# Decoder layer step with sparse paged attention, convolution, pooling and feed-forward

A Trainium2 kernel in Tile, and a series of changes to it. Each change is traced through the code, then its result is given.

`Kernel.run` is a build-time scheduler: each part of the layer is a Python generator that emits instructions and yields the modelled time at which it wants to go on, and `run` picks the task of lowest priority number whose time has come. A first `run` normalises the input, projects it with weights split into `hi` and `lo` halves and compresses the first two cached batches; a second does the attention, and a third the output projection and feed-forward part. TensorE accumulates in PSUM banks handed out by `bank_of` or `bank` and returned by `give`, ScalarE and VectorE empty them, and paged cache blocks are gathered by DMA into `stream` and `unit` tiles. Tile adds the semaphores and gives each tile a slot of its tag, so a later tile of a full tag waits until every access to an earlier one is done.

## The kernel

This version passes the check below. Parts that the changes do not touch are left out, as marked.

~~~python
from contextlib import ExitStack
import concourse.bass as bass
import concourse.tile as tile
from concourse import mybir
from concourse._compat import with_exitstack
F32 = mybir.dt.float32
F32R = mybir.dt.float32r
BF16 = mybir.dt.bfloat16
I32 = mybir.dt.int32
AF = mybir.ActivationFunctionType
OP = mybir.AluOpType
AX = mybir.AxisListType
PSUM = bass.MemoryType.PSUM
DRAM = bass.MemoryType.DRAM
P = 128
D = 1024
KT = D // P
SEQ = 1024
NB = 8
NT = 8
NS = NB * NT
T = SEQ + NS
CHUNKS = [(0, 384), (384, 384), (768, 320)]
HID = 2816
NH = HID // P
PAGES = 32
NPOOL = 320
PAST = 4096
NCMP = 255
NCMPP = 63
NEG = -1e30
FORCE = 1e4
EPS = 1e-6
ORDER = ["q0", "q1", "q2", "q3", "ks", "kw", "kc", "vc", "cg0", "ch0", "bg0", "cg1", "ch1", "bg1", "p0", "p1"]
OUT_SHAPES = {
    "yT": (P, KT, T),
    "kcvcT": (P, 2, T),
    "kskwT": (P, 2, T),
    "vtok": (9, P, 256),
    "winKV": (NB, P, 4, 256),
    "convP": (P, 2, 2),
    "convS": (P, 2, NB, 2),
    "poolP": (P, 2, 15),
    "poolS": (P, 2, NB, 15),
}
class Kernel:
    def __init__(self, ctx, tc, ins, outs):
        self.ctx, self.tc, self.nc, self.i, self.o = ctx, tc, tc.nc, ins, outs
        self.ps_ctx = None
        self.t = {"pe": 0.0, "act": 0.0, "dve": 0.0, "pool": 0.0, "dma": 0.0}
        self.table = None
        self.tasks = []
    def use(self, eng, cost, ready=0.0, table=None):
        if table is not None and table != self.table:
            self.table = table
            cost += 1.3
        self.t[eng] = max(self.t[eng], ready) + cost
        return self.t[eng]
    def spawn(self, prio, gen):
        self.tasks.append([prio if callable(prio) else lambda: prio, 0.0, gen])
    def run(self, *tasks):
        for prio, gen in tasks:
            self.spawn(prio, gen)
        while self.tasks:
            now = self.t["pe"]
            task = min((x for x in self.tasks if x[1] <= now), key=lambda x: x[0](), default=None)
            if task is None:
                task = min(self.tasks, key=lambda x: x[1])
                self.t["pe"] = task[1]
            try:
                task[1] = next(task[2]) or 0.0
            except StopIteration:
                self.tasks.remove(task)
    def hold(self, test):
        n = 0
        while not test():
            n += 1
            assert n < 100000
            yield self.t["pe"] + 0.25
    def ready(self, tag):
        return min(self.free[tag]) if self.free[tag] else self.t["pe"] + 0.25
    def take(self, tag):
        f = self.free[tag]
        f.remove(min(f))
        return self.bank(tag)
    def give(self, tag, t):
        self.free[tag].append(t)
    def bank_of(self, tag):
        while not self.free[tag] or min(self.free[tag]) > self.t["pe"]:
            yield self.ready(tag)
        return self.take(tag)
    def mm(self, out, lhsT, rhs, start, stop):
        n = 1
        for s in rhs.shape[1:]:
            n *= s
        if lhsT.dtype == F32:
            cost = 4 * max(n, 128) / 2400
            if lhsT.shape[-1] <= 64:
                cost *= 0.55 if lhsT.shape[-1] > 32 else 0.27
        else:
            cost = max(n, 256 if lhsT.dtype == F32R and n > 1 else n) / 2400
        self.t["pe"] += cost
        self.nc.tensor.matmul(out, lhsT, rhs, start=start, stop=stop)
    def tr(self, out, in_):
        self.t["pe"] += 0.11
        self.nc.tensor.transpose(out, in_, self.ident)
    def mm3(self, out, a, b, start, stop):
        self.mm(out, a[0], b[0], start, False)
        self.mm(out, a[0], b[1], False, False)
        self.mm(out, a[1], b[0], False, stop)
    def evac(self, out, in_, n, ready=None):
        r = self.t["pe"] if ready is None else ready
        if max(self.t["act"], r) + 0.06 + n * 0.00083 <= max(self.t["dve"], r) + 0.07 + n * 0.00104:
            self.nc.scalar.activation(out, in_, AF.Copy)
            return self.use("act", 0.06 + n * 0.00083, r) + 0.1
        self.nc.vector.tensor_copy(out, in_)
        return self.use("dve", 0.07 + n * 0.00104, r) + 0.1
    def split(self, hi, lo, src, n, ready=0.0, eng=None):
        self.nc.scalar.activation(hi, src, AF.Copy)
        r = self.use("act", 0.09 + n * 0.00084, ready)
        (eng or self.nc.vector).tensor_tensor(lo, src, hi.bitcast(F32), op=OP.subtract)
        return self.use("dve" if eng is None else "pool", n * (0.00107 if eng is None else 0.0023) + 0.06, r) + 0.1
    def bank(self, tag="b"):
        return self.ps.tile([P, 512], F32, name="bank", tag=tag, bufs=self.tags[tag])
    def psum_phase(self, name, tags):
        if self.ps_ctx is not None:
            self.ps_ctx.__exit__(None, None, None)
        self.ps_ctx = self.tc.tile_pool(name=name, bufs=1, space=PSUM, reuse_waits="tile")
        self.ps = self.ps_ctx.__enter__()
        self.tags = tags
        self.free = {k: [0.0] * n for k, n in tags.items()}
    def pool(self, name, side="right", **kw):
        return self.tc.tile_pool(name=name, bufs=1, side=side, reuse_waits="tile", **kw)
    def constants(self):
# ... lines 135 to 137 left out
        self.dram = self.ctx.enter_context(self.tc.tile_pool(name="dram", bufs=1, space=DRAM))
        def load(name, shape, dt=F32):
            t = c.tile(shape, dt, name="c_" + name)
            nc.gpsimd.dma_start(t, i[name])
            return t
        self.pt = c.tile([1, NB * PAGES], I32, name="pt")
        nc.sync.dma_start(self.pt, i["ptab"])
        self.load = load
        ident = c.tile([P, P], F32, name="ident")
# ... lines 147 to 150 left out
        self.ones = c.tile([P, 64], F32, name="ones")
        nc.vector.memset(self.ones, 1.0)
        self.mean_d = c.tile([P, P], F32, name="mean_d")
        nc.vector.memset(self.mean_d, 1.0 / D)
        self.mean_h = c.tile([P, P], F32, name="mean_h")
# ... lines 156 to 158 left out
        self.eps = c.tile([P, 1], F32, name="eps")
# ... lines 160 to 163 left out
    def constants2(self):
        nc, c, load = self.nc, self.c, self.load
        self.bada = load("bada", [P, 6, KT])
        self.norm1 = load("norm1", [P, KT])
        self.norm2 = load("norm2", [P, KT])
        qg = load("qgain", [P, 1])
        self.qgain = c.tile([P, 1], F32, name="qgain_s")
        nc.vector.tensor_scalar(self.qgain, qg, 0.125, None, op0=OP.mult)
        self.convw = load("convw", [P, 2, 3])
        self.convb = load("convb", [P, 2])
        self.poolsc = load("poolsc", [P, 2])
        self.mod = c.tile([P, 6, KT, 9], F32, name="mod")
        self.s1 = c.tile([P, KT, 9], F32, name="s1")
        self.s2 = c.tile([P, KT, 9], F32, name="s2")
    def pool_counts(self):
        nc, c = self.nc, self.c
        with self.pool("ctmp") as tp:
            self.pcnt = c.tile([P, 2, 16], F32, name="pcnt")
            pc = tp.tile([P, 16], F32, name="pc")
            nc.gpsimd.iota(pc, pattern=[[1, 16]], base=1, channel_multiplier=0, allow_small_or_imprecise_dtypes=True)
            pm = tp.tile([P, 2, 16], F32, name="pm")
            for k, wd in enumerate((2, 4, 8, 16)):
                h = slice(64 * (k % 2), 64 * (k % 2) + 64)
                nc.vector.tensor_scalar(pm[h, k // 2], pc[h], float(wd), None, op0=OP.min)
            nc.vector.reciprocal(self.pcnt, pm)
    def constants3(self, c):
        nc = self.nc
        with self.pool("ctmp") as tp:
            z = tp.tile([P, P], F32, name="z")
            nc.gpsimd.memset(z, 0.0)
            def mask(out, n, pattern, base, cm, op):
                m = tp.tile([P, P], F32, name="m", bufs=2)
                nc.gpsimd.affine_select(out=m[:, :n], in_=z[:, :n], compare_op=op, fill=NEG, base=base,
                                        pattern=pattern, channel_multiplier=cm)
                nc.vector.tensor_copy(out, m[:, :n])
            self.m_slc = c.tile([P, SEQ], BF16, name="m_slc")
            nc.vector.memset(self.m_slc, 0.0)
            mask(self.m_slc[:, SEQ - P:], P, [[-1, P]], 0, 1, OP.is_ge)
            self.m_edge = c.tile([P, 5 * P], BF16, name="m_edge")
# ... lines 203 to 205 left out
            self.m_cmp = c.tile([P, 63], BF16, name="m_cmp")
            nc.vector.memset(self.m_cmp, 0.0)
            mask(self.m_cmp[:, 55:], 8, [[-16, 8]], -15, 1, OP.is_ge)
            self.rowok = c.tile([P, 1], F32, name="rowok")
# ... lines 210 to 212 left out
            ti = tp.tile([P, 1], I32, name="ti")
            nc.gpsimd.iota(ti, pattern=[[0, 1]], base=0, channel_multiplier=1)
            t7 = tp.tile([P, 1], I32, name="t7")
            nc.vector.tensor_scalar(t7, ti, 7, None, op0=OP.bitwise_and)
            tv = tp.tile([P, 1], F32, name="tv")
            nc.vector.tensor_copy(tv, t7)
            di = tp.tile([P, P], I32, name="di")
            nc.gpsimd.iota(di, pattern=[[1, P]], base=P, channel_multiplier=-1)
            d7 = tp.tile([P, P], I32, name="d7")
            nc.vector.tensor_scalar(d7, di, 7, None, op0=OP.bitwise_and)
            eq = tp.tile([P, P], F32, name="eq")
            nc.vector.tensor_scalar(eq, d7, 0.0, None, op0=OP.is_equal)
            self.rsum = c.tile([P, P], F32, name="rsum")
# ... lines 226 to 229 left out
            a = tp.tile([P, 4, 64], F32, name="a")
# ... lines 231 to 233 left out
            ge = tp.tile([P, 4, 64], F32, name="ge")
            nc.vector.tensor_scalar(ge, a, 0.0, None, op0=OP.is_ge)
            ok = tp.tile([P, 4, 64], F32, name="ok")
            nc.vector.scalar_tensor_tensor(ok, a, tv[:, 0:1], ge, op0=OP.is_le, op1=OP.mult)
            self.m_new = c.tile([P, 4, 64], F32, name="m_new")
            nc.vector.tensor_scalar(self.m_new, ok, -1.0, 1e30, op0=OP.add, op1=OP.mult)
            w = tp.tile([P, 8], F32, name="w")
            nc.gpsimd.iota(w, pattern=[[1, 8]], base=0, channel_multiplier=0, allow_small_or_imprecise_dtypes=True)
            self.m_win = c.tile([P, 512], BF16, name="m_win")
            nc.vector.memset(self.m_win, 0.0)
            nc.vector.tensor_scalar(self.m_win[:, 0:8], w, tv[:, 0:1], NEG, op0=OP.is_le, op1=OP.mult)
            self.sel = c.tile([P, 4, P], F32, name="sel")
            si = tp.tile([P, 4, 2, 8, 8], F32, name="si")
# ... lines 247 to 251 left out
            hi = tp.tile([P, 8], F32, name="hi")
# ... lines 253 to 255 left out
            hg = tp.tile([P, 8], F32, name="hg")
            nc.vector.tensor_scalar(hg, hi, 0.0, None, op0=OP.is_ge)
            self.hind = c.tile([P, 8], F32, name="hind")
            nc.vector.scalar_tensor_tensor(self.hind, hi, 7.0, hg, op0=OP.is_le, op1=OP.mult)
    def ada_setup(self, pool):
        nc = self.nc
        ct = pool.tile([P, KT, 32], F32, name="ct")
        nc.scalar.dma_start(ct, self.i["cT"])
        self.sc = self.c.tile([P, KT, 32], F32, name="sc")
        nc.scalar.activation(self.sc, ct, AF.Silu)
    def ada_rounds(self, pool, rs, bufs, eng, tag, margin=0.0):
# ... lines 267 to 269 left out
        W = {}
        def load(i):
            if i < len(steps):
# ... lines 273 to 275 left out
                for g in range(4):
                    t = pool.tile([P, KT // 2, P], F32, name="wada", bufs=bufs)
# ... lines 278 to 284 left out
        for i, (x, kh) in enumerate(steps):
# ... lines 286 to 297 left out
            s = pool.tile([P, P], F32, name="ada_s", bufs=2)
# ... lines 299 to 315 left out
    def square_sum(self, pool, ss, x, k, n, ready):
        nc = self.nc
        sq = ss if k == 0 else pool.tile([P, 384], F32, name="n_t", bufs=3)
# ... lines 319 to 324 left out
    def modulate(self, pool, x, c0, n, s, sh, hi, lo, ss, at, tag="b"):
# ... lines 326 to 328 left out
        rs = pool.tile([P, 384], F32, name="n_rs")
# ... lines 330 to 335 left out
        for k in range(KT):
            t = pool.tile([P, 384], F32, name="n_t", bufs=3)
# ... lines 338 to 349 left out
    def norm_load(self, pool, c):
        c0, n = CHUNKS[c]
        x = pool.tile([P, KT, 384], F32, name="x", bufs=2)
        self.nc.scalar.dma_start(x[:, :, :n], self.i["xT"][:, :, c0:c0 + n])
        return x, self.use("dma", n * 4096 / 363e3, self.t["pe"]) + 2.0
    def norm_squares(self, pool, c, x, r):
        n = CHUNKS[c][1]
        ss = pool.tile([P, 384], F32, name="n_ss", bufs=2)
        for k in range(KT):
            r = self.square_sum(pool, ss, x[:, k, :n], k, n, r)
        return ss, r
    def compress_setup(self, pool):
        nc = self.nc
        self.w1 = self.stream_tile()
        w1 = self.w1.rearrange("p a (b m) -> p (a b) m", m=P)
        self.w1 = w1
        nc.sync.dma_start(w1, self.i["w1"].rearrange("p v k m -> p (v k) m"))
        for x in range(2):
            self.compress_load(x)
        yield self.use("dma", 2.9, self.t["pe"]) + 2.5
        acc = yield from self.bank_of("b")
        for kv in range(2):
            for k in range(KT):
                self.mm(acc[:, 2 * kv:2 * kv + 2], w1[:, kv * KT + k, :], self.pe[:, kv, k, :], k == 0, k == KT - 1)
        pa = pool.tile([P, 4], F32, name="pe_a")
        nc.vector.tensor_copy(pa, acc[:, 0:4])
        self.give("b", self.use("dve", 0.1, self.t["pe"]))
        self.pec = self.c.tile([P, 1], F32, name="pec")
        pv = pool.tile([P, 1], F32, name="pe_v")
        nc.vector.tensor_copy(pv[0:64], pa[64:128, 1:2])
        nc.vector.tensor_copy(pv[64:128], pa[0:64, 3:4])
        nc.vector.tensor_tensor(self.pec[0:64], pa[0:64, 0:1], pv[0:64], op=OP.add)
        nc.vector.tensor_tensor(self.pec[64:128], pa[64:128, 2:3], pv[64:128], op=OP.add)
        self.cmp_d = self.dram.tile([NB, P, 2, 256], F32, name="cmp_d")
    def stream_tile(self):
        return self.stream.tile([P, 8, 256], F32, name="stream", bufs=3)
    def unit_tile(self):
        return self.units.tile([P, 8, 256], F32, name="unit", bufs=2)
    def gather(self, dst, name, b, p0, n, share=0):
        nc = self.nc
        E = mybir.EngineType
        for eng, et, a, m in ((nc.sync, E.SP, 0, n - share), (nc.gpsimd, E.Pool, n - share, share)):
            if m:
                _, regs = nc.values_load_multi_w_load_instructions(
                    self.pt[0:1, b * PAGES + p0 + a:b * PAGES + p0 + a + m], engines=[et], min_val=0,
                    max_val=NPOOL - 1, skip_runtime_bounds_check_because="page tables hold page numbers of the pool")
                for j in range(m):
                    eng.dma_start(dst[:, a + j, :], self.i[name][bass.ds(regs[j], 1)].rearrange("n p f -> (n p) f"))
        self.use("pool", share * 1.04, self.t["pe"])
        return self.use("dma", (n - share) * 0.56, self.t["pe"]) + 2.5
    def compress_load(self, i):
        if i < NB * 4 and i not in self.raw:
            t = self.stream_tile()
            self.raw[i] = (t, self.gather(t, "cacheA", i // 4, i % 4 * 8, 8, 3))
    def compress(self, pool, batches, ahead):
        nc = self.nc
        last = batches[-1] * 4 + 3 + ahead
        yield from self.hold(lambda: self.ada_loaded >= 8)
        if self.w1 is None:
            yield from self.compress_setup(pool)
        for b in batches:
            vt = pool.tile([P, 2, 256], F32, name="vt")
            pre = pool.tile([P, 2, 256], F32, name="pre")
            nc.vector.memset(pre[:, :, 255:256], 0.0)
            for half in range(2):
                uv = (yield from self.bank_of("S")).rearrange("p (v n) -> p v n", v=2)
                for q in range(2):
                    i = b * 4 + half * 2 + q
                    self.compress_load(i)
                    t, at = self.raw[i]
                    yield at
                    rv = t.rearrange("p n (v k c) -> p v k n c", v=2, k=KT)
                    for kv in range(2):
                        for k in range(KT):
                            self.mm(uv[:, kv, q * 128:(q + 1) * 128], self.w1[:, kv * KT + k, :], rv[:, kv, k],
                                    k == 0, k == KT - 1)
                    del self.raw[i]
                    if i + 2 <= last:
                        self.compress_load(i + 2)
                src = uv.rearrange("p v (n g c) -> p v g n c", g=2, c=8)
                dst = slice(half * 16, half * 16 + 16)
                for g in range(2):
# ... lines 432 to 436 left out
                    nc.vector.tensor_copy(pg[64:128], src[64:128, 1, g])
                r = max(self.use("act", 0.7, self.t["pe"]), self.use("dve", 0.8, self.t["pe"]))
                self.give("S", r)
            self.spawn(0, self.compress_post(pool, b, vt, pre, r))
    def compress_post(self, pool, b, vt, pre, r):
        nc = self.nc
# ... lines 443 to 447 left out
        for t in self.cmp_tags:
            o.append((yield from self.bank_of(t)))
        for kv in range(2):
            s = slice(64 * kv, 64 * kv + 64)
            for g in range(2):
                self.mm(o[kv][64 * g:64 * g + 64, 0:256], self.w2[s, :], vt[s, g, :], True, True)
        sq = pool.tile([P, 256], F32, name="ksq")
        nc.scalar.activation(sq, o[0][:, 0:256], AF.Square)
        vc = pool.tile([P, 256], F32, name="vcT")
        nc.vector.tensor_copy(vc, o[1][:, 0:256])
        self.use("dve", 0.35, self.t["pe"])
        ko = pool.tile([P, 256], F32, name="ko")
# ... lines 460 to 464 left out
        m = yield from self.bank_of(self.cmp_tags[0])
        self.mm(m[:, 0:256], self.mean_h, sq, True, True)
        for h in range(2):
            self.tr(m[:, 256 + h * P:256 + (h + 1) * P], vc[:, h * P:(h + 1) * P])
        kv = pool.tile([P, 2, 256], F32, name="kvo")
        nc.vector.tensor_copy(kv[:, :, P:2 * P], m[:, 256:512].rearrange("p (h d) -> p h d", h=2))
# ... lines 471 to 481 left out
    def weights(self, pool, srcs, bufs=2, raw_bufs=2, lo_eng=None):
        nc = self.nc
        st = {"l": 0, "s": 0, "g": 0, "raw": {}, "hl": {}}
        def load():
            i = st["l"]
            if i < len(srcs):
                t = pool.tile([P, D], F32, name="w_raw", bufs=raw_bufs)
                nc.sync.dma_start(t, srcs[i])
                st["raw"][i] = (t, self.use("dma", 1.45, self.t["pe"]) + 2.0)
                st["l"] += 1
        def split():
            i = st["s"]
            if i < len(srcs):
                if i >= st["l"]:
                    load()
                t, at = st["raw"].pop(i)
                hi = pool.tile([P, D], F32R, name="w_hi", bufs=bufs)
                lo = pool.tile([P, D], F32R, name="w_lo", bufs=bufs)
                r = self.split(hi, lo, t, D, at, lo_eng)
                v = lambda a: a.rearrange("p (k m) -> p k m", m=P)
                st["hl"][i] = (v(hi), v(lo), r)
                st["s"] += 1
        def get():
            i = st["g"]
            if i >= st["s"]:
                split()
            st["g"] += 1
            return st["hl"].pop(i)
        return load, split, get
    def project(self, w, h, ch, n):
        acc = self.bank()
        for k in range(KT):
            self.mm3(acc[:, :n], (w[0][:, k], w[1][:, k]), (h[ch][0][:, k, :n], h[ch][1][:, k, :n]),
                     k == 0, k == KT - 1)
        return acc[:, :n]
    def token_part(self, pool, h):
        nc = self.nc
        hi = pool.tile([P, KT, 280], F32R, name="wt_hi")
        lo = pool.tile([P, KT, 280], F32R, name="wt_lo")
        for k in range(KT):
            raw = pool.tile([P, 280], F32, name="wt_raw", bufs=3)
            nc.gpsimd.dma_start(raw, self.i["wtok"][:, k])
            r = self.split(hi[:, k], lo[:, k], raw, 280, self.use("dma", 0.45, self.t["pe"]) + 2)
        yield r
        for j in range(9):
            c0 = j * P if j < 8 else T - P
            ch = next(k for k, (a, n) in enumerate(CHUNKS) if a <= c0 and c0 + P <= a + n)
            yield from self.hold(lambda: self.h_done > ch)
            yield max(self.h_at[ch])
            s = slice(c0 - CHUNKS[ch][0], c0 - CHUNKS[ch][0] + P)
            acc = self.bank()
            for k in range(KT):
                self.mm3(acc[:, :280], (h[ch][0][:, k, s], h[ch][1][:, k, s]), (hi[:, k], lo[:, k]),
                         k == 0, k == KT - 1)
            self.evac(self.vt[:, j, 0:256], acc[:, 0:256], 256)
            nc.vector.tensor_copy(self.gates[:, j, :], acc[:, 256:280])
            self.use("dve", 0.1)
            nc.gpsimd.dma_start(self.o["vtok"][j], self.vt[:, j, 0:256])
            yield 0.0
        nc.scalar.activation(self.gates, self.gates, AF.Sigmoid)
        self.use("act", 0.4, table="sigmoid")
    def head_norm(self, pool, out, acc, n, gain, tag="b", done=None):
        nc = self.nc
        sq = pool.tile([P, 384], F32, name="h_sq", bufs=2)
# ... lines 546 to 549 left out
        rs = pool.tile([P, 384], F32, name="h_rs")
# ... lines 551 to 559 left out
    def conv_steps(self, pool, j):
        nc = self.nc
        u = pool.tile([P, 2 + SEQ], F32, name="u")
        us = pool.tile([P, NB, 2 + NT], F32, name="us")
# ... lines 564 to 568 left out
        def cg(ch, acc):
            c0, n = CHUNKS[ch]
            cgs[ch] = pool.tile([P, 384], F32, name="cgs", bufs=3)
            nc.scalar.activation(cgs[ch][:, :n], acc, AF.Copy)
            self.use("act", 0.09 + n * 0.00084, self.t["pe"])
        def ch_(ch, acc):
# ... lines 575 to 577 left out
            y = ys[ch] = pool.tile([P, 384], F32, name="cy", bufs=3)
# ... lines 579 to 590 left out
        def bg(ch, acc):
            c0, n = CHUNKS[ch]
            nc.vector.tensor_tensor(ys[ch][:, :n], ys[ch][:, :n], acc, op=OP.mult)
            self.use("dve", n * 0.00107 + 0.1, self.t["pe"])
            nc.gpsimd.dma_start(self.mix_d[:, 4 + j, c0:c0 + n], ys[ch][:, :n])
        return cg, ch_, bg
    def pooling_steps(self, pool, j):
        nc = self.nc
        pw = pool.tile([P, P], F32, name="pw")
# ... lines 600 to 603 left out
        L = 15 + SEQ
        E = L + NB * 23
        e = pool.tile([P, E], F32, name="pe_x")
# ... lines 607 to 609 left out
        def step(ch, acc):
            c0, n = CHUNKS[ch]
            np_ = min(n, SEQ - c0)
            nc.scalar.activation(e[:, 15 + c0:15 + c0 + np_], acc[:, :np_], AF.Copy)
            if np_ < n:
                nc.scalar.activation(es[:, :, 15:], acc[:, np_:n].rearrange("p (b t) -> p b t", t=NT), AF.Copy)
            r = self.use("act", 0.3 + n * 0.00083, self.t["pe"])
            if ch == 2:
                self.spawn(0, finish(r))
        def finish(r):
            nc.gpsimd.dma_start(self.o["poolP"][:, j], e[:, SEQ:SEQ + 15])
            nc.gpsimd.dma_start(self.o["poolS"][:, j], es[:, :, 8:23])
            s = pool.tile([P, E], F32, name="pe_s")
            s2 = pool.tile([P, E], F32, name="pe_s2")
            def double(dst, src, sh, rows):
                nc.vector.tensor_tensor(dst[rows, sh:], src[rows, sh:], src[rows, :E - sh], op=OP.add)
                nc.vector.tensor_copy(dst[rows, :sh], src[rows, :sh])
                self.use("dve", 1.9, r)
# ... lines 628 to 636 left out
            for g, sg in enumerate((s, s2)):
                r_ = slice(64 * g, 64 * g + 64)
                iw = 1.0 / (2 << (2 * j + g))
                f = pool.tile([P, 16], F32, name="pe_f", bufs=2)
# ... lines 641 to 645 left out
            for c0, n in CHUNKS:
# ... lines 647 to 651 left out
                y = pool.tile([P, 384], F32, name="py")
                nc.scalar.activation(y[:, :n], m[:, :n], AF.Copy, scale=self.poolsc[:, j:j + 1])
                self.use("act", 0.22 + n * 0.001, self.t["pe"])
                nc.gpsimd.dma_start(self.mix_d[:, 6 + j, c0:c0 + n], y[:, :n])
            self.pooled += 1
        return step
    def input_projection(self, h):
        nc = self.nc
        yield from self.hold(lambda: self.ada_done)
        zp_ = self.pool("zout", "left")
        zp = zp_.__enter__()
        self.vt = zp.tile([P, 9, 256], F32, name="vt_")
        self.gates = zp.tile([P, 9, 24], F32, name="gates")
        self.q = zp.tile([P, 4, T], F32, name="q")
        self.zout = zp_
        with self.pool("tok", "left") as tp:
            yield from self.token_part(tp, h)
        order = ["kc", "vc", "cg0", "ch0", "bg0", "cg1", "ch1", "bg1", "p0", "p1", "ks", "kw", "q0", "q1", "q2", "q3"]
        self.ada2 = self.pool("ada2", "left")
        self.ada_pool = self.ada2.__enter__()
        with self.pool("z", "left") as z, self.pool("hn") as hn:
            load, split, get = self.weights(z, [self.i["win"][ORDER.index(n)] for n in order], raw_bufs=2, bufs=2)
            def tiles(names, step):
                for nm in names:
                    w = get()
                    load()
                    for ch, (c0, n) in enumerate(CHUNKS):
                        yield max(w[2], max(self.h_at[ch]))
                        acc = self.project(w, h, ch, n)
                        step(nm, ch, acc, c0, n)
                        if ch == 0:
                            split()
            def kcv(nm, ch, acc, c0, n):
                self.evac(self.kcv[:, nm == "vc", c0:c0 + n], acc, n)
            def qk(nm, ch, acc, c0, n):
                if nm[0] == "q":
                    out, gain, done = self.q[:, int(nm[1]), c0:c0 + n], self.qgain[:, 0:1], None
                else:
                    j = int(nm == "kw")
                    out, gain = self.ksw[:, j, c0:c0 + n], self.kgain[:, 1 + j:2 + j]
                    done = lambda: nc.gpsimd.dma_start(self.o["kskwT"][:, j, c0:c0 + n], out)
                self.spawn(0, self.head_norm(hn, out, acc, n, gain, done=done))
            load()
            load()
            split()
            self.spawn(0.5, self.late_ada())
            yield from tiles(["kc", "vc"], kcv)
            nc.gpsimd.dma_start(self.o["kcvcT"], self.kcv)
            with self.pool("conv") as cv:
                for j in range(2):
                    st = dict(zip(("cg", "ch", "bg"), self.conv_steps(cv, j)))
                    yield from tiles([n + str(j) for n in ("cg", "ch", "bg")],
                                     lambda nm, ch, acc, c0, n: st[nm[:2]](ch, acc))
            with self.pool("pooling") as pl:
                self.pooled = 0
                for j in range(2):
                    step = self.pooling_steps(pl, j)
                    yield from tiles(["p" + str(j)], lambda nm, ch, acc, c0, n: step(ch, acc))
                yield from tiles(["ks", "kw", "q0", "q1", "q2", "q3"], qk)
                yield from self.hold(lambda: self.pooled == 2 and self.heads == 18 and 5 in self.ada_at)
        self.ada2.__exit__(None, None, None)
    def late_ada(self):
        yield from self.ada_rounds(self.ada_pool, range(2, 6), 4, self.nc.sync, "b", 3.0)
    def compress_prompt(self, pool, ap):
        nc = self.nc
        w1 = pool.tile([P, 2, 32, 64], F32, name="w1g")
# ... lines 718 to 722 left out
        for kv in range(2):
            t = pool.tile([P, P], F32, name="w2b", bufs=2)
            nc.gpsimd.memset(t, 0.0)
            for g in range(2):
                s = slice(64 * g, 64 * g + 64)
                nc.sync.dma_start(t[s, s], self.i["w2"][64 * kv:64 * kv + 64])
            w2b.append(t)
        db = pool.tile([P, 2, 64], F32, name="db")
# ... lines 731 to 735 left out
        a = pool.tile([P, P], F32, name="pa")
# ... lines 737 to 766 left out
        at = pool.tile([P, P], F32, name="pat")
# ... lines 768 to 777 left out
        kcp = pool.tile([P, 64], F32, name="kcp")
# ... lines 779 to 806 left out
    def query_stack(self, pool, j):
        nc = self.nc
        qs = pool.tile([P, 2, 4, P], F32R, name="qs", bufs=2)
# ... lines 810 to 818 left out
    def scores(self, pool, u, j, half, br):
# ... lines 820 to 846 left out
        Pt = pool.tile([P, 4, SEQ], F32, name="P", bufs=2)
        ready = 0.0
        for h in range(4):
            g, r = h // 2, 2 * half + h % 2
            kh, kl = self.K[kj, g]
            st = pool.tile([P, 2, 4], F32, name="st", bufs=8)
            for x, (pieces, parts) in enumerate(banks):
                S = yield from self.bank_of("S")
# ... lines 855 to 881 left out
    def values(self, pool, u, j, half, br, Pt, seg, ready):
# ... lines 883 to 897 left out
        A = self.acc
        q = []
        def pv():
            x, n, v, pt, _ = q.pop(0)
            for g in range(2):
                self.mm(A[64 * g:64 * g + 64, 0:256], v[g], pt[:n, 256 * g:256 * g + 256],
                        br == "slc" and x == 0, br == "win" and x == len(tiles) - 1)
        for x, (col, n, v) in enumerate(tiles):
# ... lines 906 to 908 left out
            pt = pool.tile([P, 512], F32, name="pt", bufs=2)
# ... lines 910 to 917 left out
        if br == "win":
            o = pool.tile([P, 2, P], F32, name="mo", bufs=2)
# ... lines 920 to 922 left out
    def sample_setup(self, pool):
        nc = self.nc
        self.qb = pool.tile([P, NB, 64], F32, name="qb")
# ... lines 926 to 931 left out
        self.kn = pool.tile([P, 2, 64], F32, name="kn")
        nc.vector.tensor_copy(self.kn, self.ksw[:, :, SEQ:])
        self.use("dve", 1.5)
    def rows(self, b2):
        return slice(64 * b2, 64 * b2 + 64)
    def sample_select(self, pool, p, st):
        nc = self.nc
        part = pool.tile([P, 12, P], F32, name="part", bufs=2)
        nm = pool.tile([P, 12], F32, name="nm", bufs=2)
        den = pool.tile([P, 12], F32, name="den", bufs=2)
# ... lines 942 to 944 left out
        for b2 in range(2):
            t = pool.tile([P, 2, 256], F32, name="kvc", bufs=2)
# ... lines 947 to 949 left out
        S = yield from self.bank_of("S")
# ... lines 951 to 955 left out
        m0 = pool.tile([P, 2], F32, name="m0", bufs=2)
        nc.vector.tensor_reduce(m0[:, 0:1], S[:, 0:NCMP], axis=AX.X, op=OP.max, negate=True)
        pc = pool.tile([P, 257], F32, name="pc")
# ... lines 959 to 961 left out
        sn = pool.tile([P, 2, 64], F32, name="sn", bufs=2)
# ... lines 963 to 969 left out
        im = pool.tile([P, 256], F32, name="im")
        nc.vector.tensor_tensor(im, pc[:, 0:256], pc[:, 1:257], op=OP.add)
        i4 = pool.tile([P, 64], F32, name="i4", bufs=2)
# ... lines 973 to 980 left out
        ga = pool.tile([P, 3, 8], F32, name="ga", bufs=2)
        sc = pool.tile([P, 65], F32, name="scr", bufs=2)
# ... lines 983 to 986 left out
        mxs = pool.tile([P, 2, 8], F32, name="mx8", bufs=2)
        sc2 = pool.tile([P, 65], F32, name="scr2", bufs=2)
# ... lines 989 to 992 left out
        bias = pool.tile([P, 65], F32, name="bias", bufs=2)
        nc.vector.tensor_scalar(bias, sc, 0.0, NEG, op0=OP.is_ge, op1=OP.mult)
        st["bias"] = bias
        gr = pool.tile([P, 3], F32, name="gr", bufs=2)
# ... lines 997 to 1005 left out
        ct = pool.tile([P, 4, P], F32, name="ct")
# ... lines 1007 to 1020 left out
        for j in range(2):
            for b2 in range(2):
                r = self.rows(b2)
                self.mm(o[r, j * P:(j + 1) * P], ct[64:128, 2 + j, r], self.vt[64:128, 8, j * P:(j + 1) * P], True, True)
        nc.vector.tensor_copy(part[:, 8:11:2], o[:, 0:256].rearrange("p (h c) -> p h c", h=2))
        self.give("t", self.use("dve", 0.35, self.t["pe"]))
    def sample_load(self, u):
        if u >= 36:
            return None
        p, x = divmod(u, 9)
        kv = self.unit_tile()
        if x < 8:
            for b2 in range(2):
                at = self.gather(kv[:, 4 * b2:4 * b2 + 4], "cacheB", 2 * p + b2, 4 * x, 4)
        else:
            self.nc.sync.dma_start(kv.rearrange("p (b t) f -> p b t f", b=2),
                                   self.i["swinKV"][2 * p:2 * p + 2].rearrange("b p t f -> p b t f"))
            at = self.use("dma", 2.9, self.t["pe"]) + 2.5
        return kv.rearrange("p (b t) f -> p b t f", b=2), at
    def sample_attention(self, pool):
        nc = self.nc
        self.units = pool
        loads = {u: self.sample_load(u) for u in range(2)}
        sts = [{} for _ in range(4)]
        self.spawn(1, self.sample_select(pool, 0, sts[0]))
        for u in range(36):
            p, x = divmod(u, 9)
            st = sts[p]
            if x == 0 and p < 3:
                if p > 0:
                    yield from self.hold(lambda: self.combined >= p)
                self.spawn(1, self.sample_select(pool, p + 1, sts[p + 1]))
            yield from self.hold(lambda: "at" in st and u in loads)
            kv, at = loads.pop(u)
            yield max(at, st["at"])
            S = yield from self.bank_of("S")
            for b2 in range(2):
                self.mm(S[self.rows(b2), 0:512], self.qb[:, 2 * p + b2], kv[:, b2, :, 0:P], True, True)
            e = pool.tile([P, 512], F32, name="e", bufs=2)
            nx = x if x < 8 else 9
            v = lambda a: a.rearrange("p (j k) -> p j k", k=64)
            if x < 8:
                i1 = st["bias"][:, 8 * x:8 * x + 8][:, :, None].to_broadcast([P, 8, 64])
                nc.vector.tensor_tensor_reduce(out=v(e), in0=v(S[:, 0:512]), in1=i1, scale=-1.0, scalar=3e38,
                                               op0=OP.add, op1=OP.min, accum_out=st["nm"][:, nx:nx + 1])
            else:
                nc.vector.tensor_tensor_reduce(out=e, in0=S[:, 0:512], in1=self.m_win, scale=-1.0, scalar=3e38,
                                               op0=OP.add, op1=OP.min, accum_out=st["nm"][:, nx:nx + 1])
            t = self.use("dve", 0.63, self.t["pe"] + 0.1)
            self.give("S", t)
            nc.scalar.activation(e, e, AF.Exp, scale=-1.0, bias=st["nm"][:, nx:nx + 1],
                                 accum_out=st["den"][:, nx:nx + 1])
            t = self.use("act", 0.36, t + 0.1, table="exp")
            self.spawn(2, self.sample_values(pool, u, st, kv, e, nx, t + 0.2, loads))
            yield 0.0
    def sample_values(self, pool, u, st, kv, e, nx, ready, loads):
        yield ready
        tr = yield from self.bank_of("t")
        for t in range(4):
            self.tr(tr[:, t * P:(t + 1) * P], e[:, t * P:(t + 1) * P])
        pt = pool.tile([P, 512], F32, name="spt", bufs=2)
        r = self.evac(pt, tr, 512)
        self.give("t", r)
        yield r
        o = yield from self.bank_of("a")
        for t in range(4):
            for b2 in range(2):
                self.mm(o[self.rows(b2), 0:P], pt[:, t * P + 64 * b2:t * P + 64 * b2 + 64], kv[:, b2, t, P:2 * P],
                        t == 0, t == 3)
        self.give("a", self.evac(st["part"][:, nx], o[:, 0:P], P))
        loads[u + 2] = self.sample_load(u + 2)
        self.u_done += 1
        if u % 9 == 8:
            yield from self.hold(lambda: self.u_done >= u + 1)
            yield from self.sample_combine(pool, st, u // 9)
    def sample_combine(self, pool, st, p):
        nc = self.nc
        nm, den, part, gr = st["nm"], st["den"], st["part"], st["gr"]
        w = pool.tile([P, 12], F32, name="cw", bufs=2)
        ds_ = pool.tile([P, 4], F32, name="cs", bufs=2)
        dd = pool.tile([P, 12], F32, name="cd", bufs=2)
        br = ((0, 9), (9, 11))
        for x, (a, b) in enumerate(br):
            nc.vector.tensor_reduce(ds_[:, x:x + 1], nm[:, a:b], axis=AX.X, op=OP.min)
        for x, (a, b) in enumerate(br):
            nc.scalar.activation(w[:, a:b], nm[:, a:b], AF.Exp, scale=-1.0, bias=ds_[:, x:x + 1])
# ... lines 1107 to 1113 left out
        o = pool.tile([P, P], F32, name="co", bufs=2)
# ... lines 1115 to 1120 left out
        mo = pool.tile([P, 4, 2, NT], F32, name="smo", bufs=2)
# ... lines 1122 to 1138 left out
    def sample(self, opened, cp, batches):
        share = lambda: 1.9 if self.cmp_done < 2 * self.combined + 4 else 3.5
        self.spawn(share, self.compress(cp, batches, 0))
        sp = opened.enter_context(self.pool("samp", "left"))
        yield self.t["dve"]
        self.spawn(lambda: 2 + self.u_done / 36, self.sample_attention(sp))
    def residual(self, out, acc, m, c0, n, gate, x, pool):
# ... lines 1146 to 1148 left out
        if np_ < n:
            r = lambda a: a[:, np_:n].rearrange("p (b t) -> p b t", t=NT)
            tmp = pool.tile([P, NB, NT], F32, name="r_t", bufs=2)
# ... lines 1152 to 1154 left out
    def output_projection(self, wp, pool, nt, x1, h2):
# ... lines 1156 to 1162 left out
        def fetch(ch):
            c0, n = CHUNKS[ch]
            nc.scalar.dma_start(x1[ch][:, :, :n], self.i["xT"][:, :, c0:c0 + n])
            t = pool.tile([P, KT, 384], F32, name="mixc")
            nc.scalar.dma_start(t[:, :, :n], self.mix_d[:, :, c0:c0 + n])
            mx[ch] = (t, self.use("dma", n * 8192 / 363e3, self.t["pe"]) + 2.5)
        def parts(ch):
# ... lines 1170 to 1172 left out
            for k in range(KT):
                hi = pool.tile([P, 384], F32R, name="mh", bufs=10)
                lo = pool.tile([P, 384], F32R, name="ml", bufs=10)
# ... lines 1176 to 1180 left out
        for ch, (c0, n) in enumerate(CHUNKS):
# ... lines 1182 to 1184 left out
            ss = nt.tile([P, 384], F32, name="n_ss", bufs=2)
# ... lines 1186 to 1198 left out
            self.spawn(0, self.late_norm(nt, ch, x1, h2, ss, r))
    def late_norm(self, pool, ch, x1, h2, ss, ready):
        c0, n = CHUNKS[ch]
        yield ready
        yield from self.modulate(pool, x1[ch][:, :, :n], c0, n, self.s2, self.mod[:, 3], h2[ch][0], h2[ch][1], ss, self.h2_at[ch])
        self.n2_done += 1
    def ffn(self, wp, pool, x1, h2):
# ... lines 1206 to 1208 left out
        def up(t, ch, w):
            if t not in gs:
                gs[t] = tuple(pool.tile([P, T], F32R, name=n, bufs=3) for n in ("gh", "gl"))
# ... lines 1212 to 1217 left out
            s = pool.tile([P, 384], F32, name="f_s", bufs=2)
# ... lines 1219 to 1223 left out
        def down_load(t):
            raw = wp.tile([P, D], F32, name="w_raw", bufs=3)
            nc.sync.dma_start(raw, self.i["wdown"][t])
            hi = pool.tile([P, D], F32R, name="d_hi", bufs=2)
            lo = pool.tile([P, D], F32R, name="d_lo", bufs=2)
# ... lines 1229 to 1310 left out
    def tail(self, wp, x1, h2, opened):
        with self.pool("nt") as nt:
            with self.pool("out", "left") as op:
                yield from self.output_projection(wp, op, nt, x1, h2)
            fp = opened.enter_context(self.pool("ffn", "left"))
            self.spawn(1, self.ffn(wp, fp, x1, h2))
            yield from self.hold(lambda: self.n2_done >= 3)
    def build(self):
        nc = self.nc
        self.ada_at = {}
        self.h_at = [[0.0] * KT for _ in CHUNKS]
        self.h2_at = [[0.0] * KT for _ in CHUNKS]
        self.s_free = [0.0, 0.0]
        self.stacks_at = None
        self.combined = 0
        self.n2_done = 0
        self.psum_phase("ps_a", {"S": 2, "b": 6})
        self.cmp_tags = ("b", "b")
        self.raw = {}
        self.cmp_done = self.heads = self.h_done = self.v_done = self.u_done = 0
        self.ada_done = False
        self.ada_loaded = 0
        self.constants()
        st_ = self.pool("stream", "left")
        self.stream = st_.__enter__()
        cp_ = self.pool("cmp", "left")
        cp = cp_.__enter__()
        kp_ = self.pool("kv")
        kp = kp_.__enter__()
        self.ksw = kp.tile([P, 2, T], F32, name="ksw")
        self.kcv = kp.tile([P, 2, T], F32, name="kcv")
        hp_ = self.pool("h")
        hp = hp_.__enter__()
        h = [(hp.tile([P, KT, n], F32R, name=f"h_hi{c}"), hp.tile([P, KT, n], F32R, name=f"h_lo{c}"))
             for c, (_, n) in enumerate(CHUNKS)]
        self.mix_d = self.dram.tile([P, 8, T], F32, name="mix_d")
        self.w1 = None
        self.constants2()
        self.pool_counts()
        first = 2
        self.run((1, self.front(h)), (1, self.input_projection(h)), (2, self.compress(cp, range(first), 2)))
        hp_.__exit__(None, None, None)
        self.psum_phase("ps_s", {"S": 4, "t": 2, "a": 2})
        self.cmp_tags = ("t", "a")
        with self.pool("att", "left") as ap:
            self.vcp = ap.tile([64, P], F32, name="vcp")
            self.K = {(j, g): (ap.tile([P, 64 + SEQ], F32R, name=f"kh{j}{g}"), ap.tile([P, 64 + SEQ], F32R, name=f"kl{j}{g}"))
                      for j in range(2) for g in range(2)}
            with ExitStack() as opened:
                self.run((0, self.attention(ap, kp_, opened)), (3, self.sample(opened, cp, range(first, NB))))
        self.zout.__exit__(None, None, None)
        cp_.__exit__(None, None, None)
        st_.__exit__(None, None, None)
        self.psum_phase("ps_f", {"b": 8})
        rp = self.ctx.enter_context(self.pool("res"))
        x1 = [rp.tile([P, KT, n], F32, name=f"x1_{c}") for c, (_, n) in enumerate(CHUNKS)]
        h2 = [(rp.tile([P, KT, n], F32R, name=f"h2h{c}"), rp.tile([P, KT, n], F32R, name=f"h2l{c}"))
              for c, (_, n) in enumerate(CHUNKS)]
        wp = self.ctx.enter_context(self.pool("wts", "left"))
        with ExitStack() as opened:
            self.run((1, self.tail(wp, x1, h2, opened)))
        nc.sync.dma_start(self.o["winKV"], self.i["swinKV"])
        self.ps_ctx.__exit__(None, None, None)
@with_exitstack
def decoder_step(ctx: ExitStack, tc: tile.TileContext, ins, outs):
    Kernel(ctx, tc, ins, outs).build()
def layout(inp):
    import numpy as np
    c = np.ascontiguousarray
    f = {k: np.asarray(v) for k, v in inp.items()}
    def feat(a):
        return c(np.moveaxis(a.reshape((KT, P) + a.shape[1:]), 1, 0))
# ... lines 1383 to 1391 left out
    d["qgain"] = c(np.tile(f["q_norm"][0], 2)[:, None])
    d["kgain"] = c(np.tile(f["k_norm"][0], (1, 2)).T)
# ... lines 1394 to 1470 left out
def kernel(**inputs):
# ... lines 1472 to 1478 left out
    ins = {k: nc.dram_tensor("in_" + k, a.shape, _mybir.dt.from_np(a.dtype), kind="ExternalInput").ap()
           for k, a in arrays.items()}
    outs = {k: nc.dram_tensor("out_" + k, s, _mybir.dt.from_np(_np.dtype("float32")), kind="ExternalOutput").ap()
# ... lines 1482 to 1487 left out
~~~

## The check

Each version is built for the chip and then run in the instruction-level simulator with its race detector on. The run must end, and the outputs must be finite and agree with the reference within bounds. A version can fail by a data race (a PSUM bank conflict among them), a semaphore race, a deadlock, NaN or inf, wrong values, a read of memory that it has not written, or a refusal by the build. The simulator fills memory that was never written with NaN and refuses most reads of bytes that still belong to an earlier tile. Tile gives a tile its slot at its first write; tiles of one tag take their slots in the order in which the code first writes them, while other ready work may be reordered; a deadlock over slots is found when the kernel is built.

## Change 1, to the kernel above

~~~diff
--- before.py
+++ after.py
@@ -451,6 +451,7 @@
             s = slice(64 * kv, 64 * kv + 64)
             for g in range(2):
                 self.mm(o[kv][64 * g:64 * g + 64, 0:256], self.w2[s, :], vt[s, g, :], True, True)
+        self.post_free = True
         sq = pool.tile([P, 256], F32, name="ksq")
         nc.scalar.activation(sq, o[0][:, 0:256], AF.Square)
         vc = pool.tile([P, 256], F32, name="vcT")
@@ -520,7 +521,7 @@
         lo = pool.tile([P, KT, 280], F32R, name="wt_lo")
         for k in range(KT):
             raw = pool.tile([P, 280], F32, name="wt_raw", bufs=3)
-            nc.gpsimd.dma_start(raw, self.i["wtok"][:, k])
+            nc.scalar.dma_start(raw, self.i["wtok"][:, k])
             r = self.split(hi[:, k], lo[:, k], raw, 280, self.use("dma", 0.45, self.t["pe"]) + 2)
         yield r
         for j in range(9):
~~~

The change moves the `wtok` loads in `token_part` from the gpsimd DMA queue to the scalar one and sets a flag, `post_free`, in `compress_post`. Two things are to be checked: whether each scalar-queue load into the three `wt_raw` slots waits only on `split` work that can finish before it, and whether no code depends on `post_free` before it is assigned.

`token_part` makes eight loads, one per `k`, into `wt_raw` with `bufs=3`, so the loads for `k` = 3 to 7 each wait for the tile of `k - 3`. That tile has two readers, both in `split`: `self.nc.scalar.activation(hi, src, AF.Copy)` and, with `eng` None, the VectorE subtraction into `lo`. The Trainium skill's page "DMA: Bandwidth & Descriptors" says that a DMA's semaphore wait is taken on the issuing sequencer, so a waiting load now holds ScalarE's own stream. The copy for `k - 3` stands earlier in that stream, and it needs only its own load, which is earlier still. The subtraction needs that copy and nothing from a later load. Every wait points backwards and no circle forms.

`self.post_free = True` stands behind the four matmuls on `vt` in `compress_post`. The diff adds this assignment and no test of it. The version it starts from assigns the name nowhere, so a read there would have raised an AttributeError while building, and that version builds.

Verdict: it passes the check.

Result: the version passed the check.

## Change 2, on top of change 1

~~~diff
--- before.py
+++ after.py
@@ -30,6 +30,7 @@
 NCMPP = 63
 NEG = -1e30
 FORCE = 1e4
+MARGIN = 0.5
 EPS = 1e-6
 ORDER = ["q0", "q1", "q2", "q3", "ks", "kw", "kc", "vc", "cg0", "ch0", "bg0", "cg1", "ch1", "bg1", "p0", "p1"]
 OUT_SHAPES = {
@@ -63,10 +64,10 @@
             self.spawn(prio, gen)
         while self.tasks:
             now = self.t["pe"]
-            task = min((x for x in self.tasks if x[1] <= now), key=lambda x: x[0](), default=None)
+            task = min((x for x in self.tasks if x[1] + MARGIN <= now), key=lambda x: x[0](), default=None)
             if task is None:
                 task = min(self.tasks, key=lambda x: x[1])
-                self.t["pe"] = task[1]
+                self.t["pe"] = max(now, task[1])
             try:
                 task[1] = next(task[2]) or 0.0
             except StopIteration:
@@ -383,8 +384,6 @@
         self.cmp_d = self.dram.tile([NB, P, 2, 256], F32, name="cmp_d")
     def stream_tile(self):
         return self.stream.tile([P, 8, 256], F32, name="stream", bufs=3)
-    def unit_tile(self):
-        return self.units.tile([P, 8, 256], F32, name="unit", bufs=2)
     def gather(self, dst, name, b, p0, n, share=0):
         nc = self.nc
         E = mybir.EngineType
@@ -667,7 +666,7 @@
         self.zout = zp_
         with self.pool("tok", "left") as tp:
             yield from self.token_part(tp, h)
-        order = ["kc", "vc", "cg0", "ch0", "bg0", "cg1", "ch1", "bg1", "p0", "p1", "ks", "kw", "q0", "q1", "q2", "q3"]
+        order = ["kc", "vc", "cg0", "ch0", "bg0", "cg1", "ch1", "bg1", "p0", "ks", "kw", "p1", "q0", "q1", "q2", "q3"]
         self.ada2 = self.pool("ada2", "left")
         self.ada_pool = self.ada2.__enter__()
         with self.pool("z", "left") as z, self.pool("hn") as hn:
@@ -705,10 +704,11 @@
                                      lambda nm, ch, acc, c0, n: st[nm[:2]](ch, acc))
             with self.pool("pooling") as pl:
                 self.pooled = 0
-                for j in range(2):
+                for j, names in ((0, ["ks", "kw"]), (1, ["q0", "q1", "q2", "q3"])):
                     step = self.pooling_steps(pl, j)
                     yield from tiles(["p" + str(j)], lambda nm, ch, acc, c0, n: step(ch, acc))
-                yield from tiles(["ks", "kw", "q0", "q1", "q2", "q3"], qk)
+                    yield from tiles(names, qk)
+                    yield from self.hold(lambda: self.pooled > j)
                 yield from self.hold(lambda: self.pooled == 2 and self.heads == 18 and 5 in self.ada_at)
         self.ada2.__exit__(None, None, None)
     def late_ada(self):
@@ -1025,11 +1025,17 @@
                 self.mm(o[r, j * P:(j + 1) * P], ct[64:128, 2 + j, r], self.vt[64:128, 8, j * P:(j + 1) * P], True, True)
         nc.vector.tensor_copy(part[:, 8:11:2], o[:, 0:256].rearrange("p (h c) -> p h c", h=2))
         self.give("t", self.use("dve", 0.35, self.t["pe"]))
-    def sample_load(self, u):
-        if u >= 36:
-            return None
+    def sample_load(self, pool):
+        if self.cmp_done == NB and self.stream_left:
+            self.unit_free += ["stream"] * 3
+            self.stream_left = False
+        while self.unit_free and self.unit_next < 36:
+            src = self.unit_free.pop(0)
+            t = self.stream_tile() if src == "stream" else pool.tile([P, 8, 256], F32, name="unit", bufs=2)
+            self.loads[self.unit_next] = self.sample_fetch(self.unit_next, t) + (src,)
+            self.unit_next += 1
+    def sample_fetch(self, u, kv):
         p, x = divmod(u, 9)
-        kv = self.unit_tile()
         if x < 8:
             for b2 in range(2):
                 at = self.gather(kv[:, 4 * b2:4 * b2 + 4], "cacheB", 2 * p + b2, 4 * x, 4)
@@ -1040,8 +1046,11 @@
         return kv.rearrange("p (b t) f -> p b t f", b=2), at
     def sample_attention(self, pool):
         nc = self.nc
-        self.units = pool
-        loads = {u: self.sample_load(u) for u in range(2)}
+        self.loads = {}
+        self.unit_free = ["unit"] * 2
+        self.stream_left = True
+        self.unit_next = 0
+        self.sample_load(pool)
         sts = [{} for _ in range(4)]
         self.spawn(1, self.sample_select(pool, 0, sts[0]))
         for u in range(36):
@@ -1051,8 +1060,8 @@
                 if p > 0:
                     yield from self.hold(lambda: self.combined >= p)
                 self.spawn(1, self.sample_select(pool, p + 1, sts[p + 1]))
-            yield from self.hold(lambda: "at" in st and u in loads)
-            kv, at = loads.pop(u)
+            yield from self.hold(lambda: "at" in st and u in self.loads and self.u_done >= u - 1)
+            kv, at, src = self.loads.pop(u)
             yield max(at, st["at"])
             S = yield from self.bank_of("S")
             for b2 in range(2):
@@ -1072,9 +1081,9 @@
             nc.scalar.activation(e, e, AF.Exp, scale=-1.0, bias=st["nm"][:, nx:nx + 1],
                                  accum_out=st["den"][:, nx:nx + 1])
             t = self.use("act", 0.36, t + 0.1, table="exp")
-            self.spawn(2, self.sample_values(pool, u, st, kv, e, nx, t + 0.2, loads))
+            self.spawn(2, self.sample_values(pool, u, st, kv, e, nx, t + 0.2, src))
             yield 0.0
-    def sample_values(self, pool, u, st, kv, e, nx, ready, loads):
+    def sample_values(self, pool, u, st, kv, e, nx, ready, src):
         yield ready
         tr = yield from self.bank_of("t")
         for t in range(4):
@@ -1089,7 +1098,8 @@
                 self.mm(o[self.rows(b2), 0:P], pt[:, t * P + 64 * b2:t * P + 64 * b2 + 64], kv[:, b2, t, P:2 * P],
                         t == 0, t == 3)
         self.give("a", self.evac(st["part"][:, nx], o[:, 0:P], P))
-        loads[u + 2] = self.sample_load(u + 2)
+        self.unit_free.append(src)
+        self.sample_load(pool)
         self.u_done += 1
         if u % 9 == 8:
             yield from self.hold(lambda: self.u_done >= u + 1)
@@ -1346,6 +1356,7 @@
              for c, (_, n) in enumerate(CHUNKS)]
         self.mix_d = self.dram.tile([P, 8, T], F32, name="mix_d")
         self.w1 = None
+        self.post_free = True
         self.constants2()
         self.pool_counts()
         first = 2
@@ -1374,6 +1385,7 @@
         self.ps_ctx.__exit__(None, None, None)
 @with_exitstack
 def decoder_step(ctx: ExitStack, tc: tile.TileContext, ins, outs):
+    ctx.enter_context(tc.manual_schedule())
     Kernel(ctx, tc, ins, outs).build()
 def layout(inp):
     import numpy as np
~~~

The change adds `MARGIN` to task picking, interleaves pooling with `qk` tiles, lets sample units use `stream` slots, and enters `manual_schedule`. Two things are to be checked: whether `compress_post` emits its reads of the single-slot `vt` and `pre` before `compress` writes the next batch's, and whether all reads of `w1` and the compress tiles precede the handover of the `stream` slots.

`vt` and `pre` have one slot each in the `cmp` pool. `compress` ends batch 0 with `self.spawn(0, self.compress_post(pool, b, vt, pre, r))`, and `spawn` only appends a generator to `self.tasks`. The loop goes straight on to batch 1 and emits `nc.vector.memset(pre[:, :, 255:256], 0.0)`; its first chance to yield is `bank_of("S")`, behind that line. So batch 1's memset is emitted before any instruction of batch 0's `compress_post`. `self.post_free` is set, but the loop head does not test it.

`ctx.enter_context(tc.manual_schedule())` keeps each engine's emitted order, so no VectorE work behind the memset can be taken first. The memset needs the one `pre` slot, batch 0 holds it until `compress_post` has read it, and those reads stand behind the memset. The `stream` loads back up too: `w1` keeps one of three slots, two raw tiles keep the others, and the next gather waits for matmuls in the stopped sequence.

`sample_load` is first called by `sample_attention`, in the second `run`. Batch 1 belongs to the first, so the handover is never reached.

Verdict: it deadlocks.

Result: the version deadlocked.

~~~text
DeadlockException: Deadlock detected!
Tile pre_753 (needed by I-754, InstMemset from kernel.py::412) is waiting for a slot of tag 'pre' (without tag= or offset=, a tile's tag is its name) of pool 'cmp' (bufs=1); all of that tag's slots are held by pre_550.
Tile stream_901 (needed by I-925, InstDMACopy from kernel.py::396) is waiting for a slot of tag 'stream' (without tag= or offset=, a tile's tag is its name) of pool 'stream' (bufs=3); all of that tag's slots are held by stream_313, stream_774, stream_827.
If the tiles on a line above must be live at the same time, raise bufs= for their tag or give some of them another tag.
  line 1496, in kernel: with _tile.TileContext(nc) as tc:
~~~

## Change 3, on top of change 1

~~~diff
--- before.py
+++ after.py
@@ -30,6 +30,7 @@
 NCMPP = 63
 NEG = -1e30
 FORCE = 1e4
+MARGIN = 0.5
 EPS = 1e-6
 ORDER = ["q0", "q1", "q2", "q3", "ks", "kw", "kc", "vc", "cg0", "ch0", "bg0", "cg1", "ch1", "bg1", "p0", "p1"]
 OUT_SHAPES = {
@@ -395,8 +396,8 @@
                     max_val=NPOOL - 1, skip_runtime_bounds_check_because="page tables hold page numbers of the pool")
                 for j in range(m):
                     eng.dma_start(dst[:, a + j, :], self.i[name][bass.ds(regs[j], 1)].rearrange("n p f -> (n p) f"))
-        self.use("pool", share * 1.04, self.t["pe"])
-        return self.use("dma", (n - share) * 0.56, self.t["pe"]) + 2.5
+        r = self.use("pool", share * 1.04, self.t["pe"])
+        return max(r, self.use("dma", (n - share) * 0.56, self.t["pe"])) + 2.5
     def compress_load(self, i):
         if i < NB * 4 and i not in self.raw:
             t = self.stream_tile()
@@ -408,6 +409,8 @@
         if self.w1 is None:
             yield from self.compress_setup(pool)
         for b in batches:
+            yield from self.hold(lambda: self.post_free)
+            self.post_free = False
             vt = pool.tile([P, 2, 256], F32, name="vt")
             pre = pool.tile([P, 2, 256], F32, name="pre")
             nc.vector.memset(pre[:, :, 255:256], 0.0)
@@ -667,7 +670,7 @@
         self.zout = zp_
         with self.pool("tok", "left") as tp:
             yield from self.token_part(tp, h)
-        order = ["kc", "vc", "cg0", "ch0", "bg0", "cg1", "ch1", "bg1", "p0", "p1", "ks", "kw", "q0", "q1", "q2", "q3"]
+        order = ["kc", "vc", "cg0", "ch0", "bg0", "cg1", "ch1", "bg1", "p0", "ks", "kw", "p1", "q0", "q1", "q2", "q3"]
         self.ada2 = self.pool("ada2", "left")
         self.ada_pool = self.ada2.__enter__()
         with self.pool("z", "left") as z, self.pool("hn") as hn:
@@ -705,10 +708,11 @@
                                      lambda nm, ch, acc, c0, n: st[nm[:2]](ch, acc))
             with self.pool("pooling") as pl:
                 self.pooled = 0
-                for j in range(2):
+                for j, names in ((0, ["ks", "kw"]), (1, ["q0", "q1", "q2", "q3"])):
                     step = self.pooling_steps(pl, j)
                     yield from tiles(["p" + str(j)], lambda nm, ch, acc, c0, n: step(ch, acc))
-                yield from tiles(["ks", "kw", "q0", "q1", "q2", "q3"], qk)
+                    yield from tiles(names, qk)
+                    yield from self.hold(lambda: self.pooled > j)
                 yield from self.hold(lambda: self.pooled == 2 and self.heads == 18 and 5 in self.ada_at)
         self.ada2.__exit__(None, None, None)
     def late_ada(self):
@@ -1025,11 +1029,17 @@
                 self.mm(o[r, j * P:(j + 1) * P], ct[64:128, 2 + j, r], self.vt[64:128, 8, j * P:(j + 1) * P], True, True)
         nc.vector.tensor_copy(part[:, 8:11:2], o[:, 0:256].rearrange("p (h c) -> p h c", h=2))
         self.give("t", self.use("dve", 0.35, self.t["pe"]))
-    def sample_load(self, u):
-        if u >= 36:
-            return None
+    def sample_load(self, pool):
+        if self.cmp_done == NB and self.stream_left:
+            self.unit_free += ["stream"] * 3
+            self.stream_left = False
+        while self.unit_free and self.unit_next < 36:
+            src = self.unit_free.pop(0)
+            t = self.stream_tile() if src == "stream" else pool.tile([P, 8, 256], F32, name="unit", bufs=2)
+            self.loads[self.unit_next] = self.sample_fetch(self.unit_next, t) + (src,)
+            self.unit_next += 1
+    def sample_fetch(self, u, kv):
         p, x = divmod(u, 9)
-        kv = self.unit_tile()
         if x < 8:
             for b2 in range(2):
                 at = self.gather(kv[:, 4 * b2:4 * b2 + 4], "cacheB", 2 * p + b2, 4 * x, 4)
@@ -1040,8 +1050,11 @@
         return kv.rearrange("p (b t) f -> p b t f", b=2), at
     def sample_attention(self, pool):
         nc = self.nc
-        self.units = pool
-        loads = {u: self.sample_load(u) for u in range(2)}
+        self.loads = {}
+        self.unit_free = ["unit"] * 2
+        self.stream_left = True
+        self.unit_next = 0
+        self.sample_load(pool)
         sts = [{} for _ in range(4)]
         self.spawn(1, self.sample_select(pool, 0, sts[0]))
         for u in range(36):
@@ -1051,8 +1064,8 @@
                 if p > 0:
                     yield from self.hold(lambda: self.combined >= p)
                 self.spawn(1, self.sample_select(pool, p + 1, sts[p + 1]))
-            yield from self.hold(lambda: "at" in st and u in loads)
-            kv, at = loads.pop(u)
+            yield from self.hold(lambda: "at" in st and u in self.loads and self.u_done >= u - 1)
+            kv, at, src = self.loads.pop(u)
             yield max(at, st["at"])
             S = yield from self.bank_of("S")
             for b2 in range(2):
@@ -1072,9 +1085,9 @@
             nc.scalar.activation(e, e, AF.Exp, scale=-1.0, bias=st["nm"][:, nx:nx + 1],
                                  accum_out=st["den"][:, nx:nx + 1])
             t = self.use("act", 0.36, t + 0.1, table="exp")
-            self.spawn(2, self.sample_values(pool, u, st, kv, e, nx, t + 0.2, loads))
+            self.spawn(2, self.sample_values(pool, u, st, kv, e, nx, t + 0.2, src))
             yield 0.0
-    def sample_values(self, pool, u, st, kv, e, nx, ready, loads):
+    def sample_values(self, pool, u, st, kv, e, nx, ready, src):
         yield ready
         tr = yield from self.bank_of("t")
         for t in range(4):
@@ -1089,7 +1102,8 @@
                 self.mm(o[self.rows(b2), 0:P], pt[:, t * P + 64 * b2:t * P + 64 * b2 + 64], kv[:, b2, t, P:2 * P],
                         t == 0, t == 3)
         self.give("a", self.evac(st["part"][:, nx], o[:, 0:P], P))
-        loads[u + 2] = self.sample_load(u + 2)
+        self.unit_free.append(src)
+        self.sample_load(pool)
         self.u_done += 1
         if u % 9 == 8:
             yield from self.hold(lambda: self.u_done >= u + 1)
@@ -1346,6 +1360,7 @@
              for c, (_, n) in enumerate(CHUNKS)]
         self.mix_d = self.dram.tile([P, 8, T], F32, name="mix_d")
         self.w1 = None
+        self.post_free = True
         self.constants2()
         self.pool_counts()
         first = 2
~~~

The change gates `compress` batches on `post_free`, counts the pool queue in `gather`'s time, interleaves pooling with `qk` tiles, and lends `stream` slots to sample units. Two things are to be checked: whether every read of `w1` and the compress tiles is emitted before `sample_load` takes the `stream` slots, and whether `order` matches the sequence in which `tiles` calls `get`.

`sample_load` adds three `"stream"` entries only under `self.cmp_done == NB`, that is 8, a count which `share` sets against two batches per combined pair. A batch emits its 64 matmuls on `self.w1` and its raw tiles before it spawns `compress_post`, so eight compressed batches leave no such read to come. With `ahead` 0, `last` is 7 * 4 + 3 = 31, so no compress gather follows tile 31 either. A lent slot returns through `self.unit_free.append(src)`, behind the unit's last matmuls, so at most three stream units are live.

`get` counts `st["g"]` up by one per name. `order` holds kc and vc at 0 and 1, the conv names at 2 to 7, p0 at 8, ks and kw at 9 and 10, p1 at 11 and q0 to q3 at 12 to 15. `tiles` is called in that same sequence, so all sixteen agree.

`post_free` starts True in `build`. Each `compress_post`, spawned at priority 0, sets it again after its four matmuls on `vt`, and `hold` yields meanwhile, so every wait ends.

Verdict: it passes the check.

Result: the version passed the check.

## Change 4, on top of change 3

~~~diff
--- before.py
+++ after.py
@@ -396,8 +396,8 @@
                     max_val=NPOOL - 1, skip_runtime_bounds_check_because="page tables hold page numbers of the pool")
                 for j in range(m):
                     eng.dma_start(dst[:, a + j, :], self.i[name][bass.ds(regs[j], 1)].rearrange("n p f -> (n p) f"))
-        r = self.use("pool", share * 1.04, self.t["pe"])
-        return max(r, self.use("dma", (n - share) * 0.56, self.t["pe"])) + 2.5
+        self.use("pool", share * 1.04, self.t["pe"])
+        return self.use("dma", (n - share) * 0.56, self.t["pe"]) + 2.5
     def compress_load(self, i):
         if i < NB * 4 and i not in self.raw:
             t = self.stream_tile()
@@ -409,8 +409,6 @@
         if self.w1 is None:
             yield from self.compress_setup(pool)
         for b in batches:
-            yield from self.hold(lambda: self.post_free)
-            self.post_free = False
             vt = pool.tile([P, 2, 256], F32, name="vt")
             pre = pool.tile([P, 2, 256], F32, name="pre")
             nc.vector.memset(pre[:, :, 255:256], 0.0)
@@ -1389,6 +1387,7 @@
         self.ps_ctx.__exit__(None, None, None)
 @with_exitstack
 def decoder_step(ctx: ExitStack, tc: tile.TileContext, ins, outs):
+    ctx.enter_context(tc.manual_schedule())
     Kernel(ctx, tc, ins, outs).build()
 def layout(inp):
     import numpy as np
~~~

The change removes the `post_free` wait from `compress`, drops the pool queue from `gather`'s returned time, and enters `manual_schedule`. Two things are to be checked: whether `compress_post` emits its reads of the single-slot `vt` and `pre` before `compress` writes the next batch's, and whether each `gather` into a `stream` slot is emitted after the last read of that slot's earlier tile.

The tiles `vt` and `pre` come from the `cmp` pool with one slot each. With the two `post_free` lines gone, no yield stands between batch 0's `self.spawn(0, self.compress_post(pool, b, vt, pre, r))` and batch 1's `nc.vector.memset(pre[:, :, 255:256], 0.0)`. `spawn` merely appends to `self.tasks`, so the emitted sequence is batch 0's fill, batch 1's memset, and only then batch 0's `compress_post`. `tc.manual_schedule()` keeps that sequence. The memset waits for the single `pre` slot, the slot waits for `compress_post`'s reads, and those reads stand behind the memset. The circle is closed with one slot held and one wanted.

`compress_setup` fills the three `stream` slots with `w1` and raw tiles 0 and 1. After that, `self.compress_load(i + 2)` follows the 16 matmuls on raw tile `i`, so each gather is emitted after the last read of the tile it replaces. This place is in order by itself. In batch 1 it stalls all the same: `w1` and two raw tiles hold all three slots, and the matmuls that would free one belong to the stopped sequence. The time `gather` returns only steers `run`.

Verdict: it deadlocks.

Result: the version deadlocked.

~~~text
DeadlockException: Deadlock detected!
Tile pre_753 (needed by I-754, InstMemset from kernel.py::414) is waiting for a slot of tag 'pre' (without tag= or offset=, a tile's tag is its name) of pool 'cmp' (bufs=1); all of that tag's slots are held by pre_550.
Tile stream_901 (needed by I-925, InstDMACopy from kernel.py::398) is waiting for a slot of tag 'stream' (without tag= or offset=, a tile's tag is its name) of pool 'stream' (bufs=3); all of that tag's slots are held by stream_313, stream_774, stream_827.
If the tiles on a line above must be live at the same time, raise bufs= for their tag or give some of them another tag.
  line 1498, in kernel: with _tile.TileContext(nc) as tc:
~~~

## Change 5, on top of change 3

~~~diff
--- before.py
+++ after.py
@@ -64,10 +64,10 @@
             self.spawn(prio, gen)
         while self.tasks:
             now = self.t["pe"]
-            task = min((x for x in self.tasks if x[1] <= now), key=lambda x: x[0](), default=None)
+            task = min((x for x in self.tasks if x[1] + MARGIN <= now), key=lambda x: x[0](), default=None)
             if task is None:
                 task = min(self.tasks, key=lambda x: x[1])
-                self.t["pe"] = task[1]
+                self.t["pe"] = max(now, task[1])
             try:
                 task[1] = next(task[2]) or 0.0
             except StopIteration:
@@ -384,8 +384,6 @@
         self.cmp_d = self.dram.tile([NB, P, 2, 256], F32, name="cmp_d")
     def stream_tile(self):
         return self.stream.tile([P, 8, 256], F32, name="stream", bufs=3)
-    def unit_tile(self):
-        return self.units.tile([P, 8, 256], F32, name="unit", bufs=2)
     def gather(self, dst, name, b, p0, n, share=0):
         nc = self.nc
         E = mybir.EngineType
@@ -524,7 +522,7 @@
         lo = pool.tile([P, KT, 280], F32R, name="wt_lo")
         for k in range(KT):
             raw = pool.tile([P, 280], F32, name="wt_raw", bufs=3)
-            nc.scalar.dma_start(raw, self.i["wtok"][:, k])
+            nc.gpsimd.dma_start(raw, self.i["wtok"][:, k])
             r = self.split(hi[:, k], lo[:, k], raw, 280, self.use("dma", 0.45, self.t["pe"]) + 2)
         yield r
         for j in range(9):
@@ -670,7 +668,7 @@
         self.zout = zp_
         with self.pool("tok", "left") as tp:
             yield from self.token_part(tp, h)
-        order = ["kc", "vc", "cg0", "ch0", "bg0", "cg1", "ch1", "bg1", "p0", "ks", "kw", "p1", "q0", "q1", "q2", "q3"]
+        order = ["kc", "vc", "cg0", "ch0", "bg0", "cg1", "ch1", "bg1", "p0", "p1", "ks", "kw", "q0", "q1", "q2", "q3"]
         self.ada2 = self.pool("ada2", "left")
         self.ada_pool = self.ada2.__enter__()
         with self.pool("z", "left") as z, self.pool("hn") as hn:
~~~

The change adds `MARGIN` to task picking in `run`, deletes `unit_tile`, returns the `wtok` loads to the gpsimd queue, and moves `p1` ahead of `ks` and `kw` in `order`. Two things are to be checked: whether gpsimd-queue loads into `wt_raw` wait only on work that can finish, and whether `get` returns each weight tile under the name that `tiles` passes to its step.

`token_part` loads eight `wt_raw` tiles into three slots, now from the gpsimd queue. From `k` = 3 on, the load waits for the two readers of tile `k - 3`, the ScalarE copy and the VectorE subtraction in `split`. Both are emitted before that load and need only load `k - 3`, so they can finish and the loads go on. `MARGIN` and the removal of the uncalled `unit_tile` change no data.

`weights` takes its sources from `order`, and `get` returns them by the counter `st["g"]`, whatever name `tiles` holds. `order` now has p0 at 8, p1 at 9, ks at 10, kw at 11 and q0 at 12. The pooling loop still calls `tiles` for p0, then `["ks", "kw"]`, then p1, then the four q names. So call 9, named ks, gets the p1 weights; call 10, named kw, gets those of ks; call 11, named p1, gets those of kw.

`qk` therefore writes normed p1 features to `self.ksw[:, 0]` and ks features to `self.ksw[:, 1]`, while pooling half 1 is built from kw. `kskwT`, the second half of `poolP` and `poolS`, and the attention that reads `ksw` are wrong; the conv names at 2 to 7 still match.

Verdict: it gives wrong values.

Result: the version gave wrong values.

~~~text
output 0 (1, 1024, 1024): relative error 5.252e-01 (under 2e-2 is asked for); farthest at (0, 680, 423): 4.524959087371826 for -4.344939231872559
output 1 (8, 8, 1024): relative error 4.006e-01 (under 2e-2 is asked for); farthest at (3, 1, 38): 1.520257830619812 for -4.183195114135742
output 2 (1, 1, 1024, 4, 2, 64): relative error 6.593e-01 (under 2e-2 is asked for); farthest at (0, 0, 167, 2, 0, 28): -3.741109848022461 for 2.4584596157073975
output 3 (1, 8, 8, 4, 2, 64): relative error 6.571e-01 (under 2e-2 is asked for); farthest at (0, 0, 5, 2, 0, 2): -3.594367742538452 for 2.2269248962402344
output 4 (1, 1, 512, 2, 2, 64): relative error 9.533e-01 (under 2e-2 is asked for); farthest at (0, 0, 43, 0, 1, 31): 2.9531309604644775 for -3.5632197856903076
[cut]
~~~
